# A change to a kernel

A Trainium2 kernel in Tile. Each change is traced through the code before it is run; then its result is given, and at the end why.

## The inputs

From the reference program:

~~~python
D_MODEL = 1024
BATCH = 1
SEQ = 256
DEPTH = 1
MIX_DIM = D_MODEL
HEAD_DIM = 64
ATTN_DIM = MIX_DIM // 2
N_ATTN_HEADS = ATTN_DIM // HEAD_DIM
POOL_DIM = MIX_DIM - ATTN_DIM
POOL_WINDOWS = (2, 4, 8, 16)
N_POOL_GROUPS = len(POOL_WINDOWS)
POOL_GROUP_DIM = POOL_DIM // N_POOL_GROUPS
Q_BLOCK = 128
IN_DIM = POOL_DIM + 3 * ATTN_DIM + N_ATTN_HEADS
N_EXPERT_GROUPS = 4
EXPERTS_PER_GROUP = 8
TOP_K = 2
D_EXPERT = D_MODEL // 2
PLE_DIM = 256
EPS = 1e-6
kernel_name = "hybrid_pool_fox_hmoe_ple"
_drawn_inputs = setup_inputs
def setup_inputs(seed: int = 0) -> dict:
    key = jax.random.key(seed)
    ks = jax.random.split(key, 24)
    L, D, H = DEPTH, D_MODEL, N_ATTN_HEADS
    G, E, F = N_EXPERT_GROUPS, EXPERTS_PER_GROUP, D_EXPERT
    nrm = lambda k, shape, fan_in: jax.random.normal(k, shape, jnp.float32) * (fan_in ** -0.5)
    gain = lambda k, shape: 1.0 + 0.02 * jax.random.normal(k, shape, jnp.float32)
    return {
        "x": jax.random.normal(ks[0], (BATCH, SEQ, D), jnp.float32),
        "p": jax.random.normal(ks[1], (L, BATCH, SEQ, PLE_DIM), jnp.float32),
        "g_mix": gain(ks[2], (L, D)),
        "w_in": nrm(ks[3], (L, D, IN_DIM), D),
        "b_f": jnp.linspace(1.0, 4.0, H, dtype=jnp.float32)[None, :] + 0.1 * jax.random.normal(ks[4], (L, H), jnp.float32),
        "w_pool": nrm(ks[5], (L, N_POOL_GROUPS, POOL_GROUP_DIM, POOL_GROUP_DIM), POOL_GROUP_DIM),
        "s_pool": gain(ks[6], (L, POOL_DIM)),
        "w_out": nrm(ks[7], (L, MIX_DIM, D), MIX_DIM),
        "g_ffn": gain(ks[8], (L, D)),
        "w_grp": nrm(ks[9], (L, D, G), D),
        "b_grp": 0.01 * jax.random.normal(ks[10], (L, G), jnp.float32),
        "w_rt": nrm(ks[11], (L, D, G * E), D),
        "b_rt": 0.01 * jax.random.normal(ks[12], (L, G * E), jnp.float32),
        "w_e_gate": nrm(ks[13], (L, G, E, D, F), D),
        "w_e_up": nrm(ks[14], (L, G, E, D, F), D),
        "w_e_down": nrm(ks[15], (L, G, E, F, D), F),
        "g_ple": gain(ks[16], (L, D)),
        "w_ple_gate": nrm(ks[17], (L, D, D), D),
        "w_ple_proj": nrm(ks[18], (L, PLE_DIM, D), PLE_DIM),
        "g_final": gain(ks[19], (D,)),
    }
def setup_inputs(seed=0):
    import zlib
    import numpy as np
    out = dict(_drawn_inputs(seed))
    spreads = {}
    factors = {'s_pool': 2.706,
     'b_grp': 8.0,
     'b_rt': 17.559,
     'g_ple': 64.0,
     'g_final': 8.009,
     'g_ffn': 3.869}
    for name, (base, spread) in spreads.items():
        noise = np.random.default_rng([zlib.crc32(name.encode()), seed]).standard_normal(out[name].shape)
        drawn = base * np.exp(spread * noise) if base else spread * noise
        out[name] = __import__('jax').numpy.asarray(drawn.astype(out[name].dtype))
    for name, factor in factors.items():
        out[name] = (out[name] * factor).astype(out[name].dtype)
    return out
~~~

## The kernel

This version passes the check below. Parts that the changes do not touch are left out, as marked.

~~~python
from contextlib import ExitStack
import concourse.bass as bass
import concourse.tile as tile
from concourse import mybir
from concourse.masks import make_identity
from concourse._compat import with_exitstack
F32 = mybir.dt.float32
F32R = mybir.dt.float32r
BF = mybir.dt.bfloat16
I32 = mybir.dt.int32
U32 = mybir.dt.uint32
AF = mybir.ActivationFunctionType
ALU = mybir.AluOpType
AX = mybir.AxisListType
# ... lines 15 to 19 left out
def layer_kernel(ctx, tc, x, p, g_mix, w_in, b_f, w_pool, s_pool, w_out, g_ffn, w_grp, b_grp,
# ... lines 21 to 24 left out
    NE, CAP = 32, 32
    const = ctx.enter_context(tc.tile_pool(name="const", bufs=1))
    big = ctx.enter_context(tc.tile_pool(name="big", bufs=1))
    wk = ctx.enter_context(tc.tile_pool(name="wk", bufs=1))
    st = ctx.enter_context(tc.tile_pool(name="st", bufs=1))
    psA = ctx.enter_context(tc.tile_pool(name="psA", bufs=2, space=PSUM))
    psB = ctx.enter_context(tc.tile_pool(name="psB", bufs=4, space=PSUM))
    def acc(name):
        return psA.tile([128, 512], F32, tag="acc", name=name)
    def tb_(name):
        return psA.tile([128, 512], F32, tag="t", name=name)
    def bankB(name):
        return psB.tile([128, 512], F32, tag="b", name=name)
    def region(i, name, dt=F32):
        return big.tile([128, 2048], dt, tag=f"R{i}", name=name)
# ... lines 40 to 43 left out
    def quarter(i, name, dt=F32):
        return big.tile([128, 1024], dt, tag=f"Q{i}", name=name)
# ... lines 46 to 48 left out
    def by_cols(i, name, c0):
        ws = []
        for ch in range(2):
            w = region(i + ch, f"{name}{ch}").rearrange("p (k c) -> p k c", k=8)
            nc.sync.dma_start(w, win_v[:, :, c0 + 256 * ch:c0 + 256 * ch + 256])
            ws.append(w)
        return ws
    w_v = [t for kh in range(2) for t in halves((f"{8 + kh}a", f"{8 + kh}b"), f"w_v{kh}", 4)[0]]
# ... lines 57 to 74 left out
    BD = region(7, "BD")
# ... lines 76 to 90 left out
    for mh in range(4):
        w = region(16 + mh, f"w_o{mh}").rearrange("p (m d) -> p m d", m=2)
        nc.sync.dma_start(w, wo_v[:, 2 * mh:2 * mh + 2, :])
        w_o.append(w)
# ... lines 95 to 98 left out
    def rsqrt_steps(dst, sa, sb, name):
        t = st.tile([128, 3], F32, tag="rs", bufs=3, name=name)
        v, w, z = (t[:, i:i + 1] for i in range(3))
        if sb is None:
            nc.vector.tensor_scalar(v, sa, EPS, None, op0=ALU.add)
        else:
            nc.vector.tensor_scalar(v, sa, EPS, sb, op0=ALU.add, op1=ALU.add)
        yield
        nc.vector.tensor_scalar(z.bitcast(I32), v.bitcast(I32), -0.5, float(0x5F3759DF), op0=ALU.mult, op1=ALU.add)
        yield
        nc.vector.scalar_tensor_tensor(w, z, z, v, op0=ALU.mult, op1=ALU.mult)
        yield
        nc.vector.scalar_tensor_tensor(w, w, -10.0 / 3.0, w, op0=ALU.add, op1=ALU.mult)
        yield
        nc.vector.scalar_tensor_tensor(z, w, 5.0, z, op0=ALU.add, op1=ALU.mult)
        yield
        nc.vector.scalar_tensor_tensor(w, z, z, v, op0=ALU.mult, op1=ALU.mult)
        yield
        nc.vector.scalar_tensor_tensor(z, w, -64.0 / 3.0, z, op0=ALU.add, op1=ALU.mult)
        yield
        nc.vector.tensor_scalar(dst, z, -27.0 / 1024.0, None, op0=ALU.mult)
    def run(*steps):
        steps = list(steps)
        while steps:
            steps = [g for g in steps if next(g, run) is not run]
    def rsqrt(*args):
        run(rsqrt_steps(*args))
    def sumsq(dst, src, name):
        junk = wk.tile([128, src.shape[1]], BF, tag="b", bufs=2, name=name)
        return nc.scalar.activation(junk, src, AF.Square, scale=D ** -0.5, accum_out=dst)
    pin = tc.keep_in_program_order
    def split(dst, src, parts=1, pin=lambda i: i):
        a = src.shape[1] if len(src.shape) == 3 else 1
        hi, lo = (dst[:, z * 1024:(z + 1) * 1024].rearrange("p (a b) -> p a b", a=a) for z in range(2))
        if a == 1:
            hi, lo = hi[:, 0, :], lo[:, 0, :]
        for i in range(parts):
            n = src.shape[1] // parts
            r = slice(i * n, (i + 1) * n)
            pin(nc.scalar.copy(hi[:, r], src[:, r]))
            pin(nc.vector.tensor_tensor(lo[:, r], src[:, r], hi[:, r].bitcast(F32), op=ALU.subtract))
        return hi, lo
    pieces = []
    for k2 in range(4):
        pieces.append((f"v{k2}", w_v[k2]))
    POOL_ORDER = (3, 2, 1, 0)
    for nm, w, order in (("u", w_u, POOL_ORDER), ("q", w_q, range(4)), ("k", w_k, range(4))):
        for m in order:
            pieces.append((f"{nm}{m}", w[m // 2][:, :, (m % 2) * 128:(m % 2) * 128 + 128]))
    for m in range(8):
        pieces.append((f"o{m}", w_o[m // 2][:, m % 2, :]))
    ready = {}
    nsplit = [0]
    def split_upto(n, pin=lambda i: i):
        while nsplit[0] < min(n, len(pieces)):
            i = nsplit[0]
            nm, src = pieces[i]
            ready[nm] = split(region(2 + i % 3, "sp_" + nm, F32R), src, 2 if i == 0 else 1, pin)
# ... lines 157 to 168 left out
    for s in range(4):
        nc.vector.tensor_reduce(rsel[:, s:s + 1], id4[:, :, s, :], axis=AX.XY, op=ALU.add)
# ... lines 171 to 174 left out
    for i in range(2):
        for s in range(4):
            o = 4 * i + 8 * s
            nc.vector.tensor_reduce(hsel[:, i, s:s + 1], ident[:, o:o + 100:33], axis=AX.X, op=ALU.add)
# ... lines 179 to 199 left out
    aTh = region(0, "aTh", F32R).rearrange("p (k t) -> p k t", k=8)
    aTl = region(1, "aTl", F32R).rearrange("p (k t) -> p k t", k=8)
    def x_transposes(tb, kh):
        pt = (tb_ if kh else acc)(f"at{tb}{kh}")
        for k4 in range(4):
            nc.tensor.transpose(pt[:, k4 * 128:(k4 + 1) * 128], X[:, tb, 4 * kh + k4::8], ident)
        return pt.rearrange("p (k t) -> p k t", k=4), wk.tile([128, 4, 128], F32, tag="a", bufs=3, name=f"a32{tb}{kh}")
    def x_gain(ats, tb, kh):
        pt, a32 = ats[tb, kh]
        nc.vector.tensor_tensor(a32, pt, gm[:, 4 * kh:4 * kh + 4, None].to_broadcast([128, 4, 128]), op=ALU.mult)
    def x_split(ats, tb, kh, eng=nc.vector):
        r = (slice(None), slice(4 * kh, 4 * kh + 4), slice(tb * 128, (tb + 1) * 128))
        nc.scalar.copy(aTh[r], ats[tb, kh][1])
        eng.tensor_tensor(aTl[r], ats[tb, kh][1], aTh[r].bitcast(F32), op=ALU.subtract)
# ... lines 214 to 223 left out
    spin = tb_("spin")
    for i in range(8):
        nc.tensor.matmul(spin[:, 0:128], lhsT=ones, rhs=ones, start=True, stop=True)
    ats = {(tb, kh): x_transposes(tb, kh) for kh in range(2) for tb in range(2)}
# ... lines 228 to 243 left out
    ss1 = st.tile([128, 2], F32, name="ss1")
# ... lines 245 to 249 left out
    nc.scalar.copy(wfs[:, :, 0, :], wf)
    nc.vector.tensor_tensor(wfs[:, :, 1, :], wf, wfs[:, :, 0, :].bitcast(F32), op=ALU.subtract)
# ... lines 252 to 258 left out
    U = big.tile([128, 1024], F32, tag="R5b", name="U").rearrange("p (m t) -> p m t", m=4)
    for tb in range(2):
        nc.scalar.activation(V[:, tb, :], ps_v[tb], AF.Copy, scale=r1[:, tb:tb + 1])
    psf = tb_("ps_f")
# ... lines 263 to 266 left out
    psb = tb_("ps_b")
    nc.tensor.matmul(psb[:, :44], lhsT=ones[0:1, :], rhs=rows, start=True, stop=True)
    split_upto(6)
    dg = wk.tile([128, 2, 128], F32, tag="k", bufs=3, name="dg")
    for tb in range(2):
        nc.vector.tensor_scalar(dg[:, tb, :], ident, r1[:, tb:tb + 1], None, op0=ALU.mult)
    fT = wk.tile([16, T], F32, tag="k", bufs=3, name="fT")
# ... lines 274 to 276 left out
    QK = region(6, "QK").rearrange("p (z m t) -> p z m t", z=2, m=4)
    qT, kT = QK[:, 0], QK[:, 1]
    def feature_block(nm, m):
        ps = bankB(f"ps_{nm}{m}")
        wh, wl = ready[f"{nm}{m}"]
        for k in range(8):
            mm3(ps[:, :T], (wh[:, k, :], wl[:, k, :]), (aTh[:, k, :], aTl[:, k, :]), k == 0, k == 7)
        split_upto(nsplit[0] + 1)
        return ps
    def evacuate(ps, dst, m, scl=1.0):
        nc.vector.scalar_tensor_tensor(dst[:, m, :], ps[:, :T], scl, rB, op0=ALU.mult, op1=ALU.mult)
    cTh = [quarter(z, f"cTh{z}", F32R).rearrange("p (m t) -> p m t", m=4) for z in range(2)]
    cTl = [quarter(2, "cTl0", F32R).rearrange("p (m t) -> p m t", m=4)]
    def pool_group(g):
        u, src = U[:, g, :], U[:, g, :]
        for lv in range(g + 1):
            n = 1 << lv
            dst = BD[:, 512 + 256 * (lv % 2):768 + 256 * (lv % 2)]
            nc.gpsimd.tensor_copy(dst[:, 0:n], src[:, 0:n])
            nc.gpsimd.tensor_tensor(dst[:, n:T], src[:, n:T], src[:, 0:T - n], op=ALU.add)
            src = dst
        nc.gpsimd.tensor_tensor(src[:, 0:16], src[:, 0:16], ramp[:, g, :], op=ALU.mult)
        nc.gpsimd.tensor_scalar(src, src, 1.0 / WINDOWS[g], None, op0=ALU.mult)
        nc.gpsimd.tensor_tensor(u, src, u, op=ALU.subtract)
    def pool_map(g):
        ps = bankB(f"ps_y{g}")
        nc.tensor.matmul(ps[:, :T], lhsT=wpl[:, g, :], rhs=U[:, g, :], start=True, stop=True)
        nc.scalar.activation(cTh[0][:, g, :], ps[:, :T], AF.Copy, scale=sp[:, g:g + 1])
        nc.vector.scalar_tensor_tensor(cTl[0][:, g, :], ps[:, :T], sp[:, g:g + 1],
                                       cTh[0][:, g, :].bitcast(F32), op0=ALU.mult, op1=ALU.subtract)
    ps = [feature_block("u", POOL_ORDER[i]) for i in range(2)]
    pss = tb_("ps_s")
    nc.tensor.transpose(pss[:, 0:4], sprow, ident[0:4, 0:4])
    psr = tb_("ps_r")
    for tb in range(2):
        nc.tensor.matmul(psr[:, tb * 128:(tb + 1) * 128], lhsT=ones, rhs=dg[:, tb, :], start=True, stop=True)
    rB = wk.tile([128, T], F32, tag="k", bufs=3, name="rB")
# ... lines 314 to 316 left out
    for i in range(2):
        evacuate(ps[i], U, POOL_ORDER[i])
        pool_group(POOL_ORDER[i])
    LF = wk.tile([128, 2, 4, 32], F32, tag="k", bufs=3, name="LF")
    nc.gpsimd.memset(LF, 0.0)
    warm = st.tile([1, 1], F32, name="warm")
    psz = tb_("ps_z")
    for tb in range(2):
# ... lines 325 to 327 left out
    fz = st.tile([128, 2, 8], F32, name="fz")
    for tb in range(2):
        nc.vector.scalar_tensor_tensor(fz[:, tb, :], psz[:, tb * 8:tb * 8 + 8], r1[:, tb:tb + 1],
                                       bB[:, 0:8], op0=ALU.mult, op1=ALU.add)
    fe = st.tile([128, 2, 8], F32, name="fe")
    nc.vector.scalar_tensor_tensor(fe, fz, -1.0, fz, op0=ALU.mult, op1=ALU.min)
    fm = st.tile([128, 2, 8], F32, name="fm")
    nc.vector.tensor_scalar(fm, fz, 0.0, None, op0=ALU.min)
    nc.scalar.activation(fe, fe, AF.Exp)
    ps = feature_block("u", POOL_ORDER[2])
    evacuate(ps, U, POOL_ORDER[2])
# ... lines 339 to 341 left out
    ps = feature_block("u", POOL_ORDER[3])
    evacuate(ps, U, POOL_ORDER[3])
# ... lines 344 to 349 left out
    ps = feature_block("q", 0)
    evacuate(ps, qT, 0, HD ** -0.5)
    psc = tb_("ps_c")
# ... lines 353 to 356 left out
    chi = wk.tile([128, T], F32R, tag="k", bufs=3, name="chi")
    nc.scalar.copy(chi, psc[:, :T])
    chi = chi.bitcast(F32)
    clo, cpart = BD[:, 1024:1280], BD[:, 1280:1536]
    nc.vector.tensor_tensor(clo, psc[:, :T], chi, op=ALU.subtract)
    def bias_rows(name, tag, hi, lo, one):
        c = wk.tile([128, T], F32R, tag=tag, name=name)
        nc.vector.tensor_scalar(cpart, clo, lo, one, op0=ALU.mult, op1=ALU.add)
        nc.vector.scalar_tensor_tensor(c, chi, hi, cpart, op0=ALU.mult, op1=ALU.add)
# ... lines 366 to 368 left out
    for m in range(1, 4):
        ps = feature_block("q", m)
        evacuate(ps, qT, m, HD ** -0.5)
        if m < 3:
            i = m - 1
            clhs.append(bias_rows(f"clhs{i}", f"c{m}", hsel[:, i, 1:2], hsel[:, i, 3:4], hone[:, i:i + 1]))
    def scores(hp):
        S = [acc(f"S{2 * hp + s}") for s in range(2)]
# ... lines 377 to 390 left out
        for s in range(2):
            nmx = st.tile([128, 2], F32, tag="nmx", bufs=4, name=f"nmx{2 * hp + s}")
            nc.vector.tensor_reduce(nmx[:, 0:1], S[s][:, 0:128], axis=AX.X, op=ALU.max, negate=True)
            nc.vector.tensor_reduce(nmx[:, 1:2], S[s][:, 128:384], axis=AX.X, op=ALU.max, negate=True)
            nmxs.append(nmx)
        for s in range(2):
            Pm = wk.tile([128, 384], F32, tag="a", bufs=3, name=f"P{2 * hp + s}")
            rsum = st.tile([128, 2], F32, tag="rsum", bufs=4, name=f"rsum{2 * hp + s}")
# ... lines 399 to 402 left out
            Ps.append(Pm)
            rsums.append(rsum)
        for s in range(2):
            Pm = Ps[s]
            rinv = st.tile([128, 2], F32, tag="rinv", bufs=4, name=f"rinv{2 * hp + s}")
# ... lines 408 to 411 left out
    def p_transposes(hp, Ps):
        pts = []
        for s in range(2):
            pt = tb_(f"pt{2 * hp + s}")
            for b in range(3):
                nc.tensor.transpose(pt[:, b * 128:(b + 1) * 128], Ps[s][:, b * 128:(b + 1) * 128], ident)
            PT = wk.tile([128, 384], F32, tag="b", bufs=2, name=f"PT{2 * hp + s}")
            nc.scalar.copy(PT, pt[:, :384])
            pts.append(PT)
        return pts
    def values(hp, pts):
        if hp == 0:
            cTl.append(big.tile([128, 1024], F32R, tag="R5b", name="cTl1").rearrange("p (m t) -> p m t", m=4))
        po = tb_(f"pv{hp}")
# ... lines 426 to 432 left out
        nc.scalar.copy(cTh[1][:, hp, :], po[:, :T])
        nc.vector.tensor_tensor(cTl[1][:, hp, :], po[:, :T], cTh[1][:, hp, :].bitcast(F32), op=ALU.subtract)
    po = []
    def out_proj(m, tbs=(0, 1), dhs=(0, 1)):
        if not po:
            po.extend(bankB(f"po{i}") for i in range(4))
        wh, wl = ready[f"o{m}"]
        for tb in tbs:
# ... lines 441 to 448 left out
    for m in range(4):
        ps = feature_block("k", m)
        evacuate(ps, kT, m)
# ... lines 452 to 471 left out
    ss2 = st.tile([128, 2, 2], F32, name="ss2")
    r2 = const.tile([128, 2], F32, name="r2")
    L = st.tile([128, 2, 36], F32, name="L")
    gmx = st.tile([128, 2], F32, name="gmx")
    goh = st.tile([128, 2, 4], F32, name="goh")
    gfi = st.tile([128, 2], F32, name="gfi")
    ML = st.tile([128, 2, 32], F32, name="ML")
    tv = st.tile([128, 2, 8], F32, name="tv")
    ti = st.tile([128, 2, 8], U32, name="ti")
    oh = st.tile([128, 2, 2, 32], BF, name="oh")
    sel = st.tile([128, 2, 32], F32, name="sel")
    pm = ML
    oq0 = wk.tile([128, 2, 128], F32, tag="c0", name="oq0")
    orr0 = wk.tile([128, 2, 128], F32, tag="c1", name="or0")
    selr = st.tile([128, 4], F32, name="selr")
# ... lines 487 to 489 left out
    def add_mixed(tb, dh, eng=nc.vector):
        xs = X[:, tb, dh * 512:(dh + 1) * 512]
        eng.tensor_tensor(xs, xs, po[2 * tb + dh], op=ALU.add)
    def square_half(tb, dh):
        sumsq(ss2[:, tb, dh:dh + 1], X[:, tb, dh * 512:(dh + 1) * 512], f"sq2{tb}{dh}")
    def half_transposes(tb, dh):
        pt = tb_(f"tt{tb}{dh}")
# ... lines 497 to 500 left out
        nc.scalar.copy(tTs[tb][:, dh], pt.rearrange("p (k t) -> p k t", k=4))
    def half_logits(tb, dh):
        if dh == 0:
            psls[tb] = acc(f"ps_l{tb}")
# ... lines 505 to 507 left out
    def norm2(tb):
        return rsqrt_steps(r2[:, tb:tb + 1], ss2[:, tb, 0:1], ss2[:, tb, 1:2], f"r2{tb}")
    def choose_group(tb):
        t1 = slice(tb, tb + 1)
        nc.vector.scalar_tensor_tensor(L[:, tb, :], psls[tb][:, 0:36], r2[:, t1], bB[:, 8:44],
                                       op0=ALU.mult, op1=ALU.add)
        nc.vector.tensor_reduce(gmx[:, t1], L[:, tb, 0:4], axis=AX.X, op=ALU.max)
        nc.vector.scalar_tensor_tensor(goh[:, tb, :], L[:, tb, 0:4], gmx[:, t1], grev,
                                       op0=ALU.is_equal, op1=ALU.mult)
        nc.vector.tensor_reduce(gfi[:, t1], goh[:, tb, :], axis=AX.X, op=ALU.max)
        nc.vector.scalar_tensor_tensor(ML[:, tb, :].rearrange("p (g e) -> p g e", g=4),
                                       goh[:, tb, :, None].to_broadcast([128, 4, 8]), gfi[:, t1],
                                       L[:, tb, 4:36].rearrange("p (g e) -> p g e", g=4),
                                       op0=ALU.subtract, op1=ALU.add)
# ... lines 522 to 530 left out
    def count(tb):
        pcs = pcss[tb] = acc(f"ps_cs{tb}")
# ... lines 533 to 551 left out
    def first_gather(tb, ks):
        for k in ks:
            if k not in g0:
                g0[k] = tb_(f"g0{k}") if k in (4, 5) else bankB(f"g0{k}")
            nc.tensor.matmul(g0[k][:, 0:128], lhsT=X[:, tb, k::8], rhs=orr0[:, tb, :],
                             start=tb == 0, stop=tb == 1)
    def first_gain(ks):
        for k in ks:
            if k % 2:
                nc.scalar.activation(xgs[0][:, k, :], g0[k][:, 0:128], AF.Copy, scale=gf[:, k:k + 1])
# ... lines 562 to 573 left out
    run(norm2(0))
# ... lines 575 to 592 left out
    run(norm2(1), first_slots(0))
# ... lines 594 to 597 left out
    run(first_slots(1))
    first_gather(1, range(4))
    xgs, sws = {}, {}
    xgs[0] = quarter(0, "xg0").rearrange("p (k s) -> p k s", k=8)
    first_gain(range(4))
    for tb in range(2):
        all_slots(tb)
    ngm = st.tile([128, 2], F32, name="ngm")
    nc.gpsimd.tensor_scalar(ngm, gmx, -1.0, None, op0=ALU.mult)
    gex = st.tile([128, 2, 4], F32, name="gex")
    gsum = st.tile([128, 2], F32, name="gsum")
    for tb in range(2):
        nc.scalar.activation(gex[:, tb, :], L[:, tb, 0:4], AF.Exp, bias=ngm[:, tb:tb + 1],
                             accum_out=gsum[:, tb:tb + 1])
    dv = st.tile([128, 2], F32, name="dv")
    nc.gpsimd.tensor_tensor(dv, tv[:, :, 1], tv[:, :, 0], op=ALU.subtract)
    nc.scalar.activation(dv, dv, AF.Exp)
    nc.scalar.activation(warm, dv[0:1, 0:1], AF.Silu)
    comb = st.tile([128, 2, 32], F32, name="comb")
    combf = st.tile([128, 2, 32], F32, name="combf")
    ovi = st.tile([1, 1], I32, name="ovi")
    def combine_weights():
        gw = st.tile([128, 2], F32, name="gw")
        nc.vector.reciprocal(gw, gsum)
        w1 = st.tile([128, 2], F32, name="w1")
        nc.vector.tensor_scalar(w1, dv, 1.0, None, op0=ALU.add)
        nc.vector.reciprocal(w1, w1)
        nc.vector.tensor_mul(w1, w1, gw)
        w2 = st.tile([128, 2], F32, name="w2")
        nc.vector.tensor_mul(w2, w1, dv)
        nc.vector.tensor_tensor(comb, oh[:, :, 0, :], w1[:, :, None].to_broadcast([128, 2, 32]), op=ALU.mult)
        nc.vector.tensor_tensor(combf, oh[:, :, 1, :], w2[:, :, None].to_broadcast([128, 2, 32]), op=ALU.mult)
        nc.vector.tensor_add(comb, comb, combf)
    def check_capacity():
        pct = acc("ps_ct")
        for n in range(4):
            nc.tensor.matmul(pct[:, 0:32], lhsT=ones_bf, rhs=oh[:, n // 2, n % 2, :], start=n == 0, stop=n == 3)
        cmx = st.tile([128, 1], F32, name="cmx")
        nc.vector.tensor_reduce(cmx, pct[:, 0:32], axis=AX.X, op=ALU.max)
        fit = st.tile([128, 1], F32, name="fit")
        nc.vector.tensor_scalar(fit, cmx, float(CAP), None, op0=ALU.is_le)
        nc.vector.tensor_scalar(ovi, cmx[0:1, :], float(CAP), None, op0=ALU.is_gt)
        nc.vector.tensor_scalar(combf, comb, fit, None, op0=ALU.mult)
    wg_v = w_e_gate[0].rearrange("g e (p k) f -> (g e) p k f", k=8)
    wu_v = w_e_up[0].rearrange("g e (p k) f -> (g e) p k f", k=8)
    wd_v = w_e_down[0].rearrange("g e (c p) d -> (g e) p c d", p=128)
    queue = [("8a", "8b"), ("9a", "9b"), 10, 11, 12, 13, 14, 15, 0, 1, 7, 16, 17, 6, 18, 19, 2, 3, 4, ("5a", "5b")]
    def stream(name, src):
        i = queue.pop(0)
        rows = src.shape[1]
        if isinstance(i, tuple):
            ts, row = halves(i, name, rows)
            for z, t in enumerate(ts):
                nc.sync.dma_start(t, src[:, z * rows // 2:(z + 1) * rows // 2, :])
            return i, row
        w = region(i, name).rearrange("p (k c) -> p k c", k=rows)
        nc.sync.dma_start(w, src)
        return i, lambda r: w[:, r, :]
    def whole_region():
        return queue.pop(next(n for n, i in enumerate(queue) if not isinstance(i, tuple)))
    first = [None, None]
    def load_first(z):
        t = quarter(3 - z, f"w_first{z}").rearrange("p (k f) -> p k f", k=2)
# ... lines 661 to 675 stand in the diff
            return load_last()
        es = (2 * pi, 2 * pi + 1)
        gu, dn, used = {}, {}, []
        for kh in range(2):
            for nm, v in (("g", wg_v), ("u", wu_v)):
                for j, e in enumerate(es):
                    if (nm, e, kh) == ("g", 0, 0):
                        load_first(0)
                        gu[nm, j, kh] = lambda r: first[r // 2][:, r % 2, :]
                        continue
                    i, gu[nm, j, kh] = stream(f"w{nm}{e}{kh}", v[e, :, 4 * kh:4 * kh + 4, :])
                    used.append(i)
                    if (nm, e, kh) == ("u", 3, 0):
                        load_first(1)
        for ch in range(2):
            for j, e in enumerate(es):
                i, dn[j, ch] = stream(f"wd{e}{ch}", wd_v[e, :, 2 * ch:2 * ch + 2, :])
                used.append(i)
        if pi == 0:
            used[0:2] = [("8a", "9a"), ("8b", "9b")]
        queue.extend(used)
        return gu, dn
    def one_hots(q):
        oq = wk.tile([128, 2, 128], F32, tag="c0", name=f"oq{q}")
        orr = wk.tile([128, 2, 128], F32, tag="c1", name=f"or{q}")
        for tb in range(2):
            slots(oq[:, tb, :], tb, 4 * q, 4)
            nc.vector.tensor_scalar(orr[:, tb, :], oq[:, tb, :], r2[:, tb:tb + 1], None, op0=ALU.mult)
        return oq, orr
    def gather(q, kh, orr):
        if q not in xgs:
            t = quarter((0, 2)[q % 2], f"xg{q}") if q <= ZQ + 1 else late_rows[:, (q % 2) * 1024:(q % 2 + 1) * 1024]
            xgs[q] = t.rearrange("p (k s) -> p k s", k=8)
        xg = xgs[q]
        pg = tb_(f"pgx{q}{kh}")
        for k4 in range(4):
            for tb in range(2):
                nc.tensor.matmul(pg[:, k4 * 128:(k4 + 1) * 128], lhsT=X[:, tb, 4 * kh + k4::8],
                                 rhs=orr[:, tb, :], start=tb == 0, stop=tb == 1)
        nc.vector.tensor_tensor(xg[:, 4 * kh:4 * kh + 4, :], pg.rearrange("p (k t) -> p k t", k=4),
                                gf[:, 4 * kh:4 * kh + 4, None].to_broadcast([128, 4, 128]), op=ALU.mult)
    def scatter_weights(q, oq):
        oc = wk.tile([128, 2, 128], F32, tag="c2", name=f"oc{q}")
        for tb in range(2):
            nc.vector.tensor_tensor(oc[:, tb, :].rearrange("p (e s) -> p e s", e=4),
                                    oq[:, tb, :].rearrange("p (e s) -> p e s", e=4),
                                    combf[:, tb, 4 * q:4 * q + 4, None].to_broadcast([128, 4, 32]), op=ALU.mult)
        pw = tb_(f"sw{q}p")
        for tb in range(2):
            nc.tensor.transpose(pw[:, tb * 128:(tb + 1) * 128], oc[:, tb, :], ident)
        sw = wk.tile([128, 2, 128], F32, tag="k", bufs=3, name=f"sw{q}")
        nc.scalar.copy(sw, pw[:, :256].rearrange("p (b t) -> p b t", b=2))
        sws[q] = sw
    pair_w = load_pair(0)
    def gate_up(pi, kh, gu, pg):
        xg = xgs[pi // 2]
        for k in range(4 * kh, 4 * kh + 4):
            for c in range(4):
                j = c % 2
                sl = 64 * (pi % 2) + 32 * j
                nc.tensor.matmul(pg[32 * c:32 * c + 32, :], lhsT=xg[:, k, sl:sl + 32],
                                 rhs=gu["gu"[c // 2], j, kh](k % 4), start=k == 0, stop=k == 7,
                                 tile_position=(0, 32 * c))
    def hidden(pi, pg):
        act = wk.tile([128, 512], F32, tag="a", bufs=3, name=f"act{pi}")
# ... lines 741 to 743 left out
    def hidden_transposes(pi, act):
        pa = tb_(f"pa{pi}")
# ... lines 746 to 748 left out
        at = wk.tile([128, 4, 64], F32, tag="b", bufs=2, name=f"at{pi}")
        nc.vector.tensor_copy(at, pa[:, :256].rearrange("p (c s) -> p c s", c=4))
        return at
    def down(pi, act, dn):
        at = hidden_transposes(pi, act)
        pd = acc(f"pd{pi}")
        for c in range(4):
            for gI in range(4):
                j, dh = gI % 2, gI // 2
                nc.tensor.matmul(pd[32 * gI:32 * gI + 32, :], lhsT=at[:, c, 32 * j:32 * j + 32],
                                 rhs=dn[j, c // 2](c % 2)[:, dh * 512:(dh + 1) * 512],
                                 start=c == 0, stop=c == 3, tile_position=(0, 32 * gI))
        return pd
    def stack(pi, pd, ys):
        rs = slice(64 * (pi % 2), 64 * (pi % 2) + 64)
        nc.scalar.copy(ys[rs, 0:512], pd[0:64, :])
        nc.vector.tensor_copy(ys[rs, 512:1024], pd[64:128, :])
    def add_to_x(tb, dh, ps):
        xs = X[:, tb, dh * 512:(dh + 1) * 512]
        nc.vector.tensor_add(xs, xs, ps)
    Y = [bankB(f"Y{i}") for i in range(4)]
    ZQ = 4
    def scatter(q, ys):
        for i in range(4):
            nc.tensor.matmul(Y[i], lhsT=sws[q][:, i // 2, :], rhs=ys[:, (i % 2) * 512:(i % 2 + 1) * 512],
                             start=q == 0, stop=q == ZQ)
    def load_embedding():
        p_in = wk.tile([128, 2, 256], F32, tag="b", bufs=2, name="p_in")
        nc.sync.dma_start(p_in, p[0, 0].rearrange("(b p) e -> p b e", p=128))
        i, wpp = stream("wpp", w_ple_proj[0].rearrange("(k p) c -> p k c", p=128))
        queue.append(i)
        return p_in, wpp
    def embedding(p_in, wpp):
        psp = tb_("ps_p")
# ... lines 783 to 786 left out
        pT = wk.tile([128, 2, T], F32, tag="a", bufs=3, name="pT")
        nc.vector.tensor_copy(pT, psp.rearrange("p (k t) -> p k t", k=2))
        for i in range(4):
            ps = tb_(f"pp{i}")
            for k in range(2):
                nc.tensor.matmul(ps, lhsT=pT[:, k, (i // 2) * 128:(i // 2 + 1) * 128],
                                 rhs=wpp(k)[:, (i % 2) * 512:(i % 2 + 1) * 512], start=k == 0, stop=k == 1)
            nc.scalar.copy(PP[:, i // 2, (i % 2) * 512:(i % 2 + 1) * 512], ps)
    def load_gate():
        v = w_ple_gate[0].rearrange("(q p k) c -> q p k c", q=4, k=2)
        return [stream(f"wpg{i}", v[i])[1] for i in range(4)]
    ys = None
    for pi in range(2 * ZQ + 2):
        q, pr = pi // 2, pi % 2
        gu, dn = pair_w
        if pi == 2:
            PP = region(whole_region(), "PP").rearrange("p (b d) -> p b d", b=2)
            emb = load_embedding()
        if pi == 2 * ZQ + 1:
            wpg = load_gate()
            r_ht = whole_region()
            late_rows = region(whole_region(), "late_rows")
        pair_w = load_pair(pi + 1)
        pg = acc(f"pg{pi}")
        gate_up(pi, 0, gu, pg)
# ... lines 812 to 823 left out
        gate_up(pi, 1, gu, pg)
# ... lines 825 to 833 left out
        pd = down(pi, act, dn)
# ... lines 835 to 844 left out
    for i in range(4):
        add_to_x(i // 2, i % 2, Y[i])
    def dense_path():
        tD = region(r_ht, "tD").rearrange("p (k t) -> p k t", k=8)
        for tb in range(2):
            for kh in range(2):
                pt = tb_(f"td{tb}{kh}")
                for k4 in range(4):
                    nc.tensor.transpose(pt[:, k4 * 128:(k4 + 1) * 128], X[:, tb, 4 * kh + k4::8], ident)
                nc.vector.tensor_copy(tD[:, 4 * kh:4 * kh + 4, tb * 128:(tb + 1) * 128],
                                      pt.rearrange("p (k t) -> p k t", k=4))
        dgd = wk.tile([128, 2, 128], F32, tag="c0", name="dgd")
        prd = tb_("prd")
        for tb in range(2):
            nc.vector.tensor_scalar(dgd[:, tb, :], ident, r2[:, tb:tb + 1], None, op0=ALU.mult)
            nc.tensor.matmul(prd[:, tb * 128:(tb + 1) * 128], lhsT=ones, rhs=dgd[:, tb, :], start=True, stop=True)
        rbd = wk.tile([128, T], F32, tag="c1", name="rbd")
# ... lines 862 to 866 left out
        with tc.For_i(0, NE, 1) as e:
            aD = [wk.tile([128, 2, T], F32, tag="b", bufs=2, name=f"aD{z}") for z in range(2)]
            for c in range(4):
                ph = [acc(f"ph{c}{j}") for j in range(2)]
# ... lines 871 to 880 left out
            cc = st.tile([128, 2], F32, tag="cc", name="cc")
            nc.vector.tensor_copy(cc, comb[:, :, bass.ds(e, 1)].rearrange("p b o -> p (b o)"))
            for dh in range(2):
                pdd = [tb_(f"pdd{dh}{tb}") for tb in range(2)]
                for c in range(4):
                    wdc = wk.tile([128, 512], F32, tag="a", bufs=3, name=f"wdc{dh}{c}")
# ... lines 887 to 891 left out
                for tb in range(2):
                    xs = X[:, tb, dh * 512:(dh + 1) * 512]
                    nc.vector.scalar_tensor_tensor(xs, pdd[tb], cc[:, tb:tb + 1], xs, op0=ALU.mult, op1=ALU.add)
# ... lines 895 to 898 left out
    def chunk2(m):
        q, k = m // 2, m % 2
        return slice(256 * q + k, 256 * (q + 1), 2)
    hT = region(r_ht, "hT").rearrange("p (m t) -> p m t", m=8)
    for tb in range(2):
        for mh in range(2):
            pt = tb_(f"ht{tb}{mh}")
            for m4 in range(4):
                nc.tensor.transpose(pt[:, m4 * 128:(m4 + 1) * 128], X[:, tb, chunk2(4 * mh + m4)], ident)
# ... lines 908 to 911 left out
    NP, NQ = NE // 2, NE // 4
# ... lines 913 to 920 left out
    yTs, zls, ysl, zsl = {}, {}, {}, {}
    def half_of(pi):
        return slice(64 * (pi % 2), 64 * (pi % 2) + 64)
    def gained(pi):
        yTs[pi] = wk.tile([128, 8, 64], F32, tag="a", bufs=3, name=f"yT{pi}")
        pt = tb_(f"yt{pi}")
        rs = half_of(pi)
        for m in range(8):
            nc.tensor.transpose(pt[:, m * 64:(m + 1) * 64], ysl[pi // 2][rs, chunk2(m)], ident[rs, rs])
        nc.vector.tensor_tensor(yTs[pi], pt.rearrange("p (m s) -> p m s", m=8),
                                gpm[:, :, None].to_broadcast([128, 8, 64]), op=ALU.mult)
    def rows_out(pi, pd):
        q = pi // 2
        if pi % 2 == 0:
            ysl[q] = quarter(1, f"ys{q}")
            zsl[q] = quarter(3, f"zs{q}")
        stack(pi, pd, ysl[q])
        gained(pi)
    def z_rows(pi, ms=range(8)):
        if ms[0] == 0:
            zls[pi] = acc(f"zl{pi}")
        for m in ms:
            for dh in range(2):
                nc.tensor.matmul(zls[pi][64 * dh:64 * dh + 64, :], lhsT=yTs[pi][:, m, :],
                                 rhs=wpg[m // 2](m % 2)[:, dh * 512:(dh + 1) * 512],
                                 start=m == 0, stop=m == 7, tile_position=(0, 64 * dh))
        if ms[-1] == 7:
            stack(pi, zls[pi], zsl[pi // 2])
    def y_scatter(q, dh):
        pys = [tb_(f"y{q}{tb}{dh}") for tb in range(2)]
        for tb in range(2):
            nc.tensor.matmul(pys[tb], lhsT=sws[q][:, tb, :], rhs=ysl[q][:, dh * 512:(dh + 1) * 512],
                             start=True, stop=True)
        for tb in range(2):
            add_to_x(tb, dh, pys[tb])
    def z_scatter(q, n=128, gs=range(4)):
        for g in gs:
            for tb in range(2):
                nc.tensor.matmul(logits(g, tb), lhsT=sws[q][0:n, tb, :], rhs=zsl[q][0:n, 256 * g:256 * g + 256],
                                 start=False, stop=False)
    def y_scatters(q):
        for dh in range(2):
            y_scatter(q, dh)
    gfB, last = None, None
    def last_gain():
        nonlocal gfB, last
        gfr = quarter(0, "gfr")
        nc.gpsimd.dma_start(gfr[0:1, :], g_final.rearrange("(o d) -> o d", o=1))
        last = region(r_ht, "last")
        gfB = last[:, 0:D]
        for dh in range(2):
# ... lines 972 to 980 stand in the diff
            nc.vector.tensor_tensor(oq1[:, tb, :].rearrange("p (g s) -> p g s", g=4),
                                    pm[:, tb, NE - 1:NE, None].to_broadcast([128, 4, 32]),
                                    slot1[:, None, :].to_broadcast([128, 4, 32]), op=ALU.is_equal)
            nc.tensor.transpose(ps[:, tb * 128:(tb + 1) * 128], oq1[:, tb, :], ident)
        for tb in range(2):
            nc.tensor.matmul(ps[:, 256:257], lhsT=oq1[:, tb, :], rhs=combf[:, tb, NE - 1:NE],
# ... lines 987 to 994 stand in the diff
        12: ([lambda: z_scatter(5)], [], [lambda: z_rows(12)]),
        13: ([], [last_gain], [lambda: y_scatters(6), lambda: z_rows(13)]),
        14: ([lambda: z_scatter(6)], [last_slots], []),
    }
    def fill(pi, n):
        for f in todo[pi][n]:
            f()
    for pi in range(2 * ZQ + 2, NP - 1):
        gu, dn = pair_w
        pair_w = load_pair(pi + 1)
        pg = acc(f"pg{pi}")
        gate_up(pi, 0, gu, pg)
        fill(pi, 0)
        gate_up(pi, 1, gu, pg)
        act = hidden(pi, pg)
        fill(pi, 1)
        pd = down(pi, act, dn)
        rows_out(pi, pd)
        fill(pi, 2)
    ctx.enter_context(tc.manual_schedule(engines={mybir.EngineType.PE, mybir.EngineType.DVE,
                                                  mybir.EngineType.Activation}))
    pi, Q = NP - 1, NQ - 1
    gu, dn = pair_w
    ss3 = st.tile([128, 2, 2], F32, name="ss3")
# ... lines 1019 to 1025 stand in the diff
        return slice(half_of(pi).start + 32 * j, half_of(pi).start + 32 * j + 32)
    def gate_up1(j, kh):
        if kh == 0:
            pgs[j] = acc(f"pg{pi}{j}")
        for k in range(4 * kh, 4 * kh + 4):
            for c in range(4):
                nc.tensor.matmul(pgs[j][32 * c:32 * c + 32, 0:256], lhsT=xgs[Q][:, k, rows_of(j)],
                                 rhs=gu["gu"[c // 2], j, kh](k % 4)[:, 256 * (c % 2):256 * (c % 2) + 256],
                                 start=k == 0, stop=k == 7, tile_position=(0, 32 * c))
    def hidden1(j):
        a = acts[j] = wk.tile([128, 256], F32, tag="a", bufs=3, name=f"act{pi}{j}")
        nc.scalar.activation(a[64:128, :], pgs[j][0:64, 0:256], AF.Silu)
        nc.vector.tensor_mul(a[64:128, :], a[64:128, :], pgs[j][64:128, 0:256])
    def hidden_transposes1(j):
        pa = tb_(f"pa{pi}{j}")
        for c in range(2):
            nc.tensor.transpose(pa[:, c * 64:(c + 1) * 64], acts[j][64:128, c * 128:(c + 1) * 128],
                                ident[64:128, 64:128])
        ats1[j] = wk.tile([128, 2, 64], F32, tag="b", bufs=2, name=f"at{pi}{j}")
        nc.vector.tensor_copy(ats1[j], pa[:, 0:128].rearrange("p (c s) -> p c s", c=2))
    def down1(j, dh, rhs):
        pd = acc(f"pd{pi}{j}{dh}")
        for c in range(4):
            for g in range(4):
                nc.tensor.matmul(pd[32 * g:32 * g + 32, 0:128],
# ... lines 1051 to 1059 stand in the diff
        pt = tb_(f"yt{pi}{j}{dh}")
        nc.tensor.transpose(pt[:, 0:128], wide[:, j, dh, :], ident)
        nc.vector.tensor_tensor(yTs[pi][:, 4 * dh:4 * dh + 4, 32 * j:32 * j + 32],
                                pt[:, 0:128].rearrange("p (m s) -> p m s", m=4),
                                gpm[:, 4 * dh:4 * dh + 4, None].to_broadcast([128, 4, 32]), op=ALU.mult)
    def z_rows1(j, ms):
        if ms[0] == 0:
            zl1[j] = acc(f"zl{pi}{j}")
        for m in ms:
            for g in range(4):
                nc.tensor.matmul(zl1[j][32 * g:32 * g + 32, 0:256], lhsT=yTs[pi][:, m, 32 * j:32 * j + 32],
                                 rhs=wpg[m // 2](m % 2)[:, 256 * g:256 * g + 256],
                                 start=m == 0, stop=m == 7, tile_position=(0, 32 * g))
    def square3(dh):
        for tb in range(2):
            sumsq(ss3[:, tb, dh:dh + 1], X[:, tb, dh * 512:(dh + 1) * 512], f"sq3{tb}{dh}")
    z_rows(pi - 1, range(2))
    gate_up1(0, 0)
    z_rows(pi - 1, range(2, 6))
    gate_up1(0, 1)
    hidden1(0)
    z_rows(pi - 1, range(6, 8))
    hidden_transposes1(0)
    for dh in range(2):
# ... lines 1084 to 1093 stand in the diff
    gate_up1(1, 1)
    hidden1(1)
    z_scatter(Q, 96, range(2, 4))
    hidden_transposes1(1)
# ... lines 1098 to 1115 stand in the diff
                for g in gs:
# ... lines 1117 to 1123 stand in the diff
    sgs = [wk.tile([128, 512], F32, tag="a", bufs=3, name=f"sg{i}") for i in range(3)] + [last[:, 1024:1536]]
    sl = [(i // 2, slice((i % 2) * 512, (i % 2 + 1) * 512)) for i in range(4)]
    def gate(i):
        tb, ds = sl[i]
        for c in range(2):
            nc.scalar.activation(sgs[i][:, 256 * c:256 * c + 256], logits(2 * (i % 2) + c, tb), AF.Sigmoid,
                                 scale=r3[:, tb:tb + 1])
    def weigh(i):
        tb, ds = sl[i]
        nc.vector.tensor_mul(sgs[i], sgs[i], PP[:, tb, ds])
    def add(i, eng=nc.vector):
        tb, ds = sl[i]
        eng.tensor_tensor(X[:, tb, ds], X[:, tb, ds], sgs[i], op=ALU.add)
    def square(i):
        tb, ds = sl[i]
        sumsq(ss4[:, tb, i % 2:i % 2 + 1], X[:, tb, ds], f"sq4{i}")
    def gain(i, eng=nc.vector):
        tb, ds = sl[i]
        eng.tensor_tensor(sgs[i], X[:, tb, ds], gfB[:, ds], op=ALU.mult)
    def store(i, eng):
        tb, ds = sl[i]
        if eng is nc.vector:
            nc.vector.tensor_scalar(sgs[i], sgs[i], r4[:, tb:tb + 1], None, op0=ALU.mult)
        else:
            nc.scalar.activation(sgs[i], sgs[i], AF.Copy, scale=r4[:, tb:tb + 1])
        (nc.sync if i % 2 else nc.scalar).dma_start(out_v[:, tb, ds], sgs[i])
    def norm4(tb):
        return rsqrt_steps(r4[:, tb:tb + 1], ss4[:, tb, 0:1], ss4[:, tb, 1:2], f"r4{tb}")
    for i in range(4):
        gate(i)
    weigh(0)
    add(0, nc.gpsimd)
    weigh(1)
    add(1)
    weigh(2)
    add(2)
    weigh(3)
    add(3)
    for i in range(4):
        square(i)
    gain(0, nc.gpsimd)
    gain(1, nc.gpsimd)
    gain(2, nc.gpsimd)
    run(norm4(0))
    gain(3)
    store(0, nc.scalar)
    store(1, nc.vector)
    run(norm4(1))
    store(2, nc.scalar)
    store(3, nc.vector)
_INS = ['x', 'p', 'g_mix', 'w_in', 'b_f', 'w_pool', 's_pool', 'w_out', 'g_ffn', 'w_grp', 'b_grp',
        'w_rt', 'b_rt', 'w_e_gate', 'w_e_up', 'w_e_down', 'g_ple', 'w_ple_gate', 'w_ple_proj', 'g_final']
_OUTS = [((1, 256, 1024), 'float32')]
def kernel(**inputs):
# ... lines 1178 to 1184 left out
    for name in _INS:
        a = _np.ascontiguousarray(inputs[name])
        arrays[f"in_{name}_dram"] = a
        args.append(nc.dram_tensor(f"in_{name}_dram", a.shape, _mybir.dt.from_np(a.dtype), kind="ExternalInput").ap())
    for i, (shape, dtype) in enumerate(_OUTS):
        dt = _mybir.dt.from_np(_np.dtype(dtype))
        args.append(nc.dram_tensor(f"out_{i}_dram", shape, dt, kind="ExternalOutput").ap())
# ... lines 1192 to 1195 left out
~~~

## The check

Each version is built for the chip and then run in the instruction-level simulator with its race detector on. The run must end, and the outputs must be finite and agree with the reference within bounds. A version can fail by a data race, a semaphore race, a deadlock, NaN or inf, wrong values, a read of memory that it has not written, or a refusal by the build. The simulator fills memory that was never written with NaN and refuses most reads of bytes that still belong to an earlier tile. Tile gives a tile its slot at its first write; tiles of one tag take their slots in the order in which the code first writes them, while other ready work may be reordered; a deadlock over slots is found when the kernel is built.

## Change 1, to the kernel above

~~~diff
--- before.py
+++ after.py
@@ -661,15 +661,17 @@
         nc.sync.dma_start(t, wg_v[0, :, 2 * z:2 * z + 2, :])
         first[z] = t
     def load_last():
-        gu, dn = {}, {}
+        gu, dn, used = {}, {}, []
         for j in range(2):
             e = NE - 2 + j
             for kh in range(2):
                 for nm, v in (("g", wg_v), ("u", wu_v)):
-                    gu[nm, j, kh] = stream(f"w{nm}{e}{kh}", v[e, :, 4 * kh:4 * kh + 4, :])[1]
+                    i, gu[nm, j, kh] = stream(f"w{nm}{e}{kh}", v[e, :, 4 * kh:4 * kh + 4, :])
+                    used.append(i)
             for h in range(2):
                 part = wd_v[e, :, :, 512 * h:512 * h + 512] if j else wd_v[e, :, 2 * h:2 * h + 2, :]
                 dn[j, h] = stream(f"wd{e}{h}", part)[1]
+        queue.extend(used)
         return gu, dn
     def load_pair(pi):
         if pi == NE // 2 - 1:
@@ -972,9 +974,13 @@
             ps = tb_(f"gfb{dh}")
             nc.tensor.matmul(ps, lhsT=ones[0:1, :], rhs=gfr[0:1, dh * 512:(dh + 1) * 512], start=True, stop=True)
             nc.scalar.copy(gfB[:, dh * 512:(dh + 1) * 512], ps)
-    sw1 = w1 = None
+    swq = sw1 = w = None
     def last_slots():
-        nonlocal sw1, w1
+        nonlocal swq, sw1, w
+        w = st.tile([128, 2], F32, name="w")
+        nc.vector.tensor_reduce(w[:, 0:1], sws[NQ - 1], axis=AX.XY, op=ALU.add)
+        swq = wk.tile([128, 2, 128], F32R, tag="k", bufs=3, name="swq")
+        nc.vector.tensor_scalar(swq, sws[NQ - 1], 0.0, None, op0=ALU.is_gt)
         oq1 = wk.tile([128, 2, 128], F32, tag="c0", name="oq1")
         ps = tb_("sw1p")
         for tb in range(2):
@@ -987,8 +993,7 @@
                              start=tb == 0, stop=tb == 1)
         sw1 = wk.tile([128, 2, 128], F32R, tag="c1", name="sw1")
         nc.scalar.copy(sw1, ps[:, 0:256].rearrange("p (b t) -> p b t", b=2))
-        w1 = st.tile([128, 1], F32, name="w1l")
-        nc.scalar.copy(w1, ps[:, 256:257])
+        nc.scalar.copy(w[:, 1:2], ps[:, 256:257])
     todo = {
         10: ([lambda: z_part(0)], [lambda: z_part(1)], [lambda: z_part(2)]),
         11: ([lambda: z_part(3)], [lambda: z_rows(10)], [lambda: y_scatters(5), lambda: z_rows(11)]),
@@ -1019,7 +1024,8 @@
     r3 = const.tile([128, 2], F32, name="r3")
     pgs, acts, ats1, zl1 = {}, {}, {}, {}
     wide, zhl = (big.tile([128, 512], dt, tag=f"R{i}", name=nm)
-                 for i, dt, nm in zip(queue.pop(), (F32, F32R), ("wide", "zhl")))
+                 for i, dt, nm in zip(queue.pop(0), (F32, F32R), ("wide", "zhl")))
+    yhl = region(whole_region(), "yhl", F32R).rearrange("p (n d) -> p n d", n=2)
     wide = wide.rearrange("p (j d c) -> p j d c", j=2, d=2)
     zh, zlo = zhl[:, 0:256], zhl[:, 256:512]
     def rows_of(j):
@@ -1051,9 +1057,24 @@
                                  lhsT=ats1[j][:, c % 2, 32 * (c // 2):32 * (c // 2) + 32],
                                  rhs=rhs(c)[:, chunk2(g)], start=c == 0, stop=c == 3, tile_position=(0, 32 * g))
         nc.scalar.copy(wide[:, j, dh, :], pd[:, 0:128])
-    def rows1(j, dh, eng):
+    def weighed_pair(d, wt, src):
+        hi, lo = d
+        nc.scalar.activation(hi, src, AF.Copy, scale=wt)
+        nc.vector.scalar_tensor_tensor(lo, src, wt, hi.bitcast(F32), op0=ALU.mult, op1=ALU.subtract)
+    def last_rows(dh):
         for g in range(4):
-            eng.tensor_copy(ysl[Q][rows_of(j), chunk2(4 * dh + g)], wide[32 * g:32 * g + 32, j, dh, :])
+            weighed_pair([yhl[rows_of(1), n, chunk2(4 * dh + g)] for n in range(2)], w[32 * g:32 * g + 32, 1:2],
+                         wide[32 * g:32 * g + 32, 1, dh, :])
+    def y_last(dh):
+        pys = [(acc if tb and dh else tb_)(f"yl{tb}{dh}") for tb in range(2)]
+        for tb in range(2):
+            for n in range(2):
+                nc.tensor.matmul(pys[tb], lhsT=swq[:, tb, :], rhs=yhl[:, n, dh * 512:(dh + 1) * 512],
+                                 start=n == 0, stop=n == 1)
+        return pys
+    def add_last(dh, pys):
+        for tb in range(2):
+            add_to_x(tb, dh, pys[tb])
     def gained1(j, dh):
         if pi not in yTs:
             yTs[pi] = wk.tile([128, 8, 64], F32, tag="a", bufs=3, name=f"yT{pi}")
@@ -1084,10 +1105,12 @@
         down1(0, dh, lambda c: dn[0, c // 2](c % 2)[:, 512 * dh:512 * dh + 512])
     for dh in range(2):
         gained1(0, dh)
-        rows1(0, dh, nc.gpsimd)
+        for g in range(4):
+            nc.gpsimd.tensor_copy(ysl[Q][rows_of(0), chunk2(4 * dh + g)], wide[32 * g:32 * g + 32, 0, dh, :])
     z_rows1(0, range(4))
     gate_up1(1, 0)
     z_rows1(0, range(4, 8))
+    weighed_pair([yhl[0:96, n, :] for n in range(2)], w[0:96, 0:1], ysl[Q][0:96, :])
     for g in range(4):
         nc.scalar.copy(zsl[Q][rows_of(0), 256 * g:256 * g + 256], zl1[0][32 * g:32 * g + 32, 0:256])
     z_scatter(Q, 96, range(2))
@@ -1098,18 +1121,20 @@
     nc.scalar.activation(warm, ones[0:1, 0:1], AF.Sigmoid)
     down1(1, 0, dn[1, 0])
     gained1(1, 0)
-    rows1(1, 0, nc.vector)
+    last_rows(0)
     down1(1, 1, dn[1, 1])
-    y_scatter(Q, 0)
+    ys0 = y_last(0)
     gained1(1, 1)
-    rows1(1, 1, nc.vector)
+    last_rows(1)
+    add_last(0, ys0)
     square3(0)
-    z_rows1(1, range(4))
-    y_scatter(Q, 1)
+    z_rows1(1, range(2))
+    ys1 = y_last(1)
+    z_rows1(1, range(2, 8))
+    add_last(1, ys1)
     square3(1)
-    z_rows1(1, range(4, 8))
-    nc.scalar.activation(zh, zl1[1][:, 0:256], AF.Copy, scale=w1)
-    nc.vector.scalar_tensor_tensor(zlo, zl1[1][:, 0:256], w1, zh.bitcast(F32), op0=ALU.mult, op1=ALU.subtract)
+    run(*(rsqrt_steps(r3[:, tb:tb + 1], ss3[:, tb, 0:1], ss3[:, tb, 1:2], f"r3{tb}") for tb in range(2)))
+    weighed_pair((zh, zlo), w[:, 1:2], zl1[1][:, 0:256])
     for gs in ((0, 1), (2, 3)):
         for tb in range(2):
             for n, part in enumerate((zh, zlo)):
@@ -1117,7 +1142,6 @@
                     rs = slice(32 * g, 32 * g + 32)
                     nc.tensor.matmul(logits(g, tb), lhsT=sw1[rs, tb, :], rhs=part[rs, :], start=False,
                                      stop=tb == 1 and n == 1, tile_position=(32 * g, 0))
-    run(*(rsqrt_steps(r3[:, tb:tb + 1], ss3[:, tb, 0:1], ss3[:, tb, 1:2], f"r3{tb}") for tb in range(2)))
     r4 = const.tile([128, 2], F32, name="r4")
     ss4 = st.tile([128, 2, 2], F32, name="ss4")
     out_v = out[0].rearrange("(b p) d -> p b d", p=128)
~~~

### Trace

1. Inventory, in diff order.
- `load_last` records its eight gate/up regions and appends them to `queue`.
- `last_slots` adds `w` [128,2] in `st`, a reduce over `sws[NQ - 1]`, and `swq` [128,2,128] F32R in `wk` tag "k" (3 slots). The old `w1` becomes `w[:, 1:2]`.
- `queue.pop()` becomes `queue.pop(0)`, and `yhl` takes a whole region.
- `rows1` gives way to `weighed_pair`, `last_rows`, `y_last` and `add_last`. `y_last` takes PSUM tags "t" and "acc".
- The tail is reordered: a `weighed_pair` on rows 0:96, `y_last(0)` before `gained1(1, 1)`, `add_last(0, ys0)` after it, `z_rows1(1)` split 2/6, and the r3 steps moved up.

2. Does `queue.pop(0)` still yield a two-name tuple? Let A=("8a","9a"), B=("8b","9b"), T5=("5a","5b"). After `load_pair(0)` (11 streams) and pairs 1 and 2 (12 each), the queue is 19,2,3,4,T5,A,B,10..15,0,1,7,16,17,6,18. At pi=2, PP takes 19 and wpp moves 2 to the back, leaving 19 entries. After pair 3 the head is 1. Pairs 4 to 9 rotate by 72 mod 19 = 15, so the head is 13. The gate takes 13,14,15,0, `r_ht`=1 and `late_rows`=7. The 13 left are 16,17,6,18,2,3,4,T5,A,B,10,11,12. Pairs 10 to 14 rotate by -1 each, giving A,B,10,11,12,16,17,6,18,2,3,4,T5. `load_last` takes twelve and T5 remains, which the old `pop()` got. Appending A,B,10,11,17,6,18,2 puts T5 at the head, so `pop(0)` gives the same tuple.

3. `whole_region()` then skips A and B and returns 10. Region 10 holds expert 30's gate rows for kh=1, read last by `gate_up1(0, 1)`. The first write of `yhl` comes after `gate_up1(1, 0)`, so that reader is earlier on PE and the slot can be released.

4. Are all bytes of `yhl` written? For pi=15, `rows_of(0)`=64:96 and `rows_of(1)`=96:128. Rows 0:96 are filled whole for both n. `last_rows(dh)` writes rows 96:128 at `chunk2(4 * dh + g)`. With dh=0 these are columns 0:256 even, 0:256 odd, 256:512 even and odd; dh=1 gives 512:1024. `y_last(dh)` reads only its own half, after `last_rows(dh)`. `ysl[Q]` rows 96:128 have lost their writer, but no remaining read reaches them: the tail reads `ysl[Q][0:96, :]`.

5. Values: each slot row of `sws[7]` has at most one token, so the XY sum is that weight and `is_gt` gives its one-hot. The product equals the old weight. `w[:, 1:2]` is the last expert's weight repeated over the four 32-row groups, as `w[32 * g:32 * g + 32, 1:2]` needs. Python scope: `w` is assigned at layer level and is `nonlocal` in `last_slots`; `stream` and `rsqrt_steps` have their own.

6. Tag "k": the printed todo lists contain no `scatter_weights`, so sw5, sw6 and sw7 would exist before the pi=10 loop; the calls are in left-out lines. `swq` would then take sw5's slot, last read by `z_scatter(5)` at pi=12. `swq` is written at pi=14, which closes this as far as printed.

7. Operands of `last_rows`: `scalar_tensor_tensor(lo, src, wt, hi.bitcast(F32), ...)` has `src` = `wide[32 * g:32 * g + 32, 1, dh, :]`, starting at partition 0 for g=0, while `hi` = `yhl[rows_of(1), ...]` starts at 96. Both are SBUF inputs in different quadrants. The Trainium skill's VectorE page says the compiler back end compares start partitions for this instruction and refuses a mismatch with NCC_IBIR297. The old `rows1` used one-input copies and could not meet it. The rows 0:96 call starts every operand at 0 and is clean; the zh/zlo call reads PSUM at 0. This is a real build fault if the back end is reached.

8. PSUM slots in the tail. `ctx.enter_context(tc.manual_schedule(engines={PE, DVE, Activation}))` is entered before it, and by its name the code order holds on those queues. Tag "t" has `bufs=2`. The "t" tiles in write order are yt(1,0), yl00, yl10, then yt(1,1). For dh=0, `(acc if tb and dh else tb_)` gives `tb_` for both tb, because `dh` is 0. So yl00 and yl10 hold both "t" slots.

9. Who frees one? The last access of yl00 is `add_to_x(0, 0, pys[0])`, in `add_last(0, ys0)`. The code order is:
`ys0 = y_last(0)`
`gained1(1, 1)`
`last_rows(1)`
`add_last(0, ys0)`
Inside `gained1(1, 1)`, `pt = tb_(...)` is first written by `nc.tensor.transpose(pt[:, 0:128], wide[:, 1, 1, :], ident)`. That PE write needs yl00's slot. The next DVE instruction is the `tensor_tensor` reading `pt`. After it come the DVE halves of `last_rows(1)`, and only then the add.

10. Does this close into a cycle? The transpose waits for a "t" slot, the slot waits for DVE's add of yl00, the add stands behind DVE's multiply in the kept order, and the multiply waits for the transpose. No other instruction releases yl00 or yl10: yl10's last reader is also in `add_last(0)`. The old `y_scatter(Q, 0)` issued its adds before `gained1(1, 1)`, so the slots came free there. Only freedom to hoist the add on DVE could break the cycle, and DVE is in the manual set.

11. Remaining places. For dh=1, y_last takes one "t" and one "acc". The acc order is pd(1,0), pd(1,1), zl(1), yl11. zl(1) takes pd(1,0)'s slot and yl11 takes pd(1,1)'s, which the ScalarE copy to `wide` has released by then. No cycle there. The r3 steps follow both `square3` calls, so `ss3` is fully written. The z scatter still reads `sw1` and zh/zlo after `weighed_pair`.

12. Weighing: two faults lie at build level. The slot cycle over PSUM tag "t" would be found while Tile schedules, before the back end could check the quadrants in `last_rows`. The cycle rests on the kept order of DVE. If that order were loose, the refusal of step 7 would be next. The forecast is a deadlock found at the build, with a refusal as the second candidate.

Verdict before the run: it deadlocks (chance of passing: 7 in 100).

### Result

The version deadlocked.

~~~text
DeadlockException: Deadlock detected!
Tile yt1511_3818 (needed by I-3819, InstMatmult from kernel.py::1082) is waiting for a slot of tag 't' of pool 'psA' (bufs=2); all of that tag's slots are held by yl00_3812, yl10_3813.
If the tiles on a line above must be live at the same time, raise bufs= for their tag or give some of them another tag.
  line 1216, in kernel: with _tile.TileContext(nc) as tc:
~~~

## Trying a fix

Steps 9 and 10 found it: `yt1511` waits on tag `t` (`bufs=2`), held by `yl00` and `yl10`, whose adds stand later on DVE. Moving `yl10` to `acc` keeps the deferred adds. Step 7's quadrant mismatch in `last_rows` needs operands that all start at partition 96.

~~~diff
--- before.py
+++ after.py
@@ -1064,8 +1064,9 @@
     def last_rows(dh):
         for g in range(4):
-            weighed_pair([yhl[rows_of(1), n, chunk2(4 * dh + g)] for n in range(2)], w[32 * g:32 * g + 32, 1:2],
-                         wide[32 * g:32 * g + 32, 1, dh, :])
+            nc.vector.tensor_copy(ysl[Q][rows_of(1), chunk2(4 * dh + g)], wide[32 * g:32 * g + 32, 1, dh, :])
+        cols = slice(512 * dh, 512 * dh + 512)
+        weighed_pair([yhl[rows_of(1), n, cols] for n in range(2)], w[rows_of(1), 1:2], ysl[Q][rows_of(1), cols])
     def y_last(dh):
-        pys = [(acc if tb and dh else tb_)(f"yl{tb}{dh}") for tb in range(2)]
+        pys = [(acc if tb else tb_)(f"yl{tb}{dh}") for tb in range(2)]
         for tb in range(2):
             for n in range(2):
~~~

`yt1511` takes the slot of `yt1510`, freed by an earlier DVE multiply. The `acc` order becomes pd(1,0), pd(1,1), yl10, zl(1), yl11; each slot's last reader precedes its next writer on the kept queues. `w[96:128, 1:2]` holds the same expert's weights, and the copies fill `ysl[Q]` rows 96:128 before the pair reads them. What remains open is the left-out code and faults that the deadlock hid, such as a race in the new tail. Chance of passing: 85 in 100.

The patched version passed the check.

The run confirms that the slot cycle is gone; the patched version was not run on a chip. The changed line of `y_last` cures the fault, adds no order between the adds and `gained1(1, 1)`, and keeps the adds deferred, at the price of one more `acc` tile. The change to `last_rows` gives up the direct step from `wide` to `yhl`. No run tested it alone, so the pass does not prove it necessary.

## Why change 1 failed

The rule: a third tile of a two-slot tag cannot be first written until a holder's last access has run, and that access must not itself wait, through the kept orders and the data, for that first write. The slot count comes from the code; the kept order is read from the name `manual_schedule` and agrees with the result.

On a chip. The build stops while the instructions are being ordered, so no program exists and nothing reaches a chip.

The trace in hindsight. The forecast of a deadlock was right, and steps 8 to 10 decided it.

Step 7 claims more than the runs show in "This is a real build fault if the back end is reached": the deadlock came first and the patch aligned the operands before the next run, so no run shows this build refusing such starts. Tile takes such an instruction and makes the later Vector instructions that can hang with it wait. The refusal NCC_IBIR297 that the Trainium skill's VectorE page describes is the compiler back end's, and it remains a reason to align the operands. Step 12's "two faults lie at build level" and "the refusal of step 7 would be next" claim too much in the same way.

Step 6 rested on left-out lines for the sw tiles, and step 10 on the name `manual_schedule`. The pass of the patched version settles the doubt over `swq` for this check. The patch gives the 'acc' tag one more tile than step 11 counted, and that order passed too.

To carry over. When a change puts other work between a tile's producer and its last reader, under a kept engine order, list the tiles of that tag first written between the two and compare the live count with `bufs`. Where it is exceeded, check whether the last reader that would free a slot waits for one of those tiles.
